# A change to a kernel

A Trainium2 kernel in raw Bass. Each change is traced through the code before it is run; then its result is given, and at the end why.

## The inputs

From the reference program:

~~~python
D_MODEL = 1024
BATCH = 1
SEQ = 512
DEPTH = 1
MLSTM_HEADS = 4
MLSTM_HEAD_DIM = D_MODEL // MLSTM_HEADS
MLSTM_WIDTH = MLSTM_HEADS * MLSTM_HEAD_DIM
MLSTM_CONV = 4
MLSTM_CHUNK = 128
ATTN_GROUPS = ((128, 1), (512, 4), (2048, 16))
ATTN_HEADS_PER_GROUP = 8
ATTN_HEAD_DIM = 64
ATTN_N_GROUPS = len(ATTN_GROUPS)
ATTN_HEADS = ATTN_N_GROUPS * ATTN_HEADS_PER_GROUP
ATTN_WIDTH = ATTN_HEADS * ATTN_HEAD_DIM
ATTN_OUT = ATTN_HEADS_PER_GROUP * ATTN_HEAD_DIM
ATTN_BLOCK = 128
N_BUCKETS = 32
MAX_DISTANCE = 2048
D_FF = -(-8 * D_MODEL // (3 * 256)) * 256
EPS = 1e-6
IN_SIZES = (MLSTM_WIDTH, MLSTM_WIDTH, MLSTM_WIDTH, 2 * MLSTM_HEADS, MLSTM_WIDTH,
            ATTN_WIDTH, ATTN_WIDTH, ATTN_WIDTH, 2 * D_MODEL)
IN_WIDTH = sum(IN_SIZES)
GLA_HEADS = 4
GLA_DK = 128
GLA_DV = 256
GLA_GATE_RANK = 16
GLA_TAU = 16.0
GLA_CHUNK = 64
NSA_HEADS = 8
NSA_GROUPS = 2
NSA_REP = NSA_HEADS // NSA_GROUPS
NSA_DH = 64
NSA_CMP_LEN = 32
NSA_CMP_STRIDE = 16
NSA_SLC_LEN = 64
def setup_inputs(seed=0):
    out = dict(first_inputs(seed))
    for name, value in second_inputs(seed + 1).items():
        if name != "x":
            out[name + "_2"] = value
    return out
def setup_inputs(seed=0):
    import zlib
    import numpy as np
    out = dict(_drawn_inputs(seed))
    spreads = {}
    factors = {'conv_b': 5.586, 'mlstm_norm_g': 4.632, 'nsa_cmp_pe_k_2': 29.98, 'norm_ffn_g': 3.435}
    for name, (base, spread) in spreads.items():
        noise = np.random.default_rng([zlib.crc32(name.encode()), seed]).standard_normal(out[name].shape)
        drawn = base * np.exp(spread * noise) if base else spread * noise
        out[name] = jnp.asarray(drawn.astype(out[name].dtype))
    for name, factor in factors.items():
        out[name] = (out[name] * factor).astype(out[name].dtype)
    return out
~~~

## The kernel

This version passes the check below. Parts that the changes do not touch are left out, as marked.

~~~python
# ... lines 1 to 3 stand in the diff
from contextlib import ExitStack
D = 1024
S = 512
DFF = 2816
NR = 3
# ... lines 9 to 14 stand in the diff
COLS = {}
_at = 0
for _name, _n in [("mix_g", 8), ("conv_w", 64), ("conv_b", 16), ("mnorm", 8), ("ffn_g", 8), ("final_g", 8),
                  ("pre2", 8), ("post2", 8), ("fpre2", 8), ("fpost2", 8), ("balpha", 4), ("glag", 2),
# ... lines 19 to 35 left out
              [("nq", 2), ("nq", 3), ("ks", 0), ("kw", 0), ("vs", 0), ("vw", 0)])]
def unit_order():
    u = []
# ... lines 39 to 50 stand in the diff
    def head(h, between):
        own = [("qm", 0), ("qm", 1), ("km", 0), ("km", 1), ("vm", 0), ("vm", 1)]
        if h == 0:
# ... lines 54 to 58 left out
    def pair(hp):
# ... lines 60 to 98 left out
UNITS = unit_order()
# ... lines 100 to 106 left out
NSA_PARTS = [(0, (0, 1)), (3, (0,)), (3, (1,)), (2, (0,)), (2, (1,)), (1, (0, 1))]
def lo_on_pool(i):
    return i % 2 == 1 and i > 1 and i != 7 and UNITS[i][0] in BUSY_DVE
def unit_of(name, j=0, k0=0):
# ... lines 111 to 116 stand in the diff
    def next(self, *name):
        self.n += self.by
        self.named(*name)
        return self.sem, self.by
    def named(self, *name):
        assert self.reached.setdefault(name, (self.sem, self.n)) == (self.sem, self.n), name
class Waits:
    def __init__(self, eng):
        self.eng, self.passed = eng, {}
    def wait_ge(self, sem, value):
        if sem is not None and self.passed.get(id(sem), 0) < value:
            self.passed[id(sem)] = value
            self.eng.wait_ge(sem, value)
# ... lines 130 to 132 left out
class Order:
    def __init__(self):
        self.ring, self.taken, self.turn = [0, 1, 2, 3], 0, 0
        self.holder, self.bank, self.before, self.later = {}, {}, {}, []
        self.turns_apart, self.fresh, self.steps = False, None, []
    def hold(self, bank, *key):
        self.bank[key], self.before[key] = bank, self.holder.get(bank)
        self.holder[bank] = key
    def sum_bank(self, *key):
        self.hold(self.ring[self.taken % len(self.ring)], *key)
        self.taken += 1
# ... lines 144 to 146 left out
    def none(self, *a):
# ... lines 148 to 154 left out
    decay = decay_exp = final_norm = gla_scores = gla_updates = gla_states = gla_outs = gla_scaled = gla_gated = none
    split_yg = compress_load = compress_blocks = compress = compress_out = none
    enter_nsa = nsa_scores = nsa_softmax = nsa_scale = nsa_turn = nsa_out = none
    nsa_exp = few_exp = attention_exp = rest_yb = none
# ... lines 159 to 164 stand in the diff
        self.e, self.work, self.points = e, list(work), points
        self.total, self.q, self.acc, self.done = 4 * sum(isinstance(x, int) for x in self.work), 0, 0, 0
# ... lines 167 to 191 left out
    def drain(self, last=False):
# ... lines 193 to 203 left out
def flush(e, turns=True):
    settle(e)
    now = sorted(e.later, key=lambda x: x[0] != "unit")
    e.later = []
    for what, i, part in now:
# ... lines 209 to 258 left out
def evict(e, i):
    e.evict(i)
    if UNITS[i][0] == "gr":
        e.fresh = i
    if UNITS[i][0] in PARTS or UNITS[i][:1] + UNITS[i][2:3] == ("down", 16):
        e.later.append(("unit", i, 1))
def unit(e, i):
    nk = UNITS[i][3]
    ahead(e, i)
    e.sum_bank("sum", i)
    if nk == 6:
        e.products(i, range(6))
    else:
        e.products(i, range(nk // 2))
        flush(e, not e.turns_apart)
        e.products(i, range(nk // 2, nk))
    flush(e, not e.turns_apart)
    evict(e, i)
def lead(e, a, norm, last=True):
    b, c = a + 1, a + 2
    if norm == "n3":
        return lead_two(e, a)
    for q in range(4):
        if q == 0:
            ahead(e, a)
            e.sum_bank("sum", a)
        if q == 3:
            e.turn_bank("mean", norm)
            e.mean(norm)
        e.products(a, range(2 * q, 2 * q + 2))
        if q % 2:
            flush(e)
        if q == 0:
            e.sum_bank("sum", b)
        e.products(b, range(2 * q, 2 * q + 2))
        if q % 2:
            flush(e)
    ahead(e, b)
    quarter(e, c, 0)
    quarter(e, c, 1)
    e.norm_root(norm)
    evict(e, a)
    flush_all(e)
    evict(e, b)
    quarter(e, c, 2)
    quarter(e, c, 3)
    if last:
        evict(e, c)
def lead_post(e, a):
    b, c, d = a + 1, a + 2, a + 3
    for i in (a, b, c):
        e.sum_bank("sum", i)
    for k in range(4):
        for i in (a, b, c):
            e.hi_products(i, k)
        for i in (a, b, c):
            e.lo_products(i, k)
    for i in (a, b, c):
        e.products(i, (4, 5))
    e.products(a, (6, 7))
    e.post_sum((3, 4, 5))
    ahead(e, b)
    e.post_sum((6, 7))
    e.products(b, (6, 7))
    e.products(c, (6, 7))
    ahead(e, c)
    quarter(e, d, 0)
    e.turn_bank("mean", "n5")
    e.mean("n5")
    quarter(e, d, 1)
    quarter(e, d, 2)
    e.norm_root("n5")
    evict(e, a)
    flush_all(e)
    evict(e, b)
    quarter(e, d, 3)
    evict(e, c)
    evict(e, d)
# ... lines 337 to 352 left out
    for norm in ("n3", "n4"):
# ... lines 354 to 413 left out
    e.turns_apart = True
# ... lines 415 to 432 left out
    e.turns_apart = False
# ... lines 434 to 437 left out
    at = 9
# ... lines 439 to 451 left out
        e.turns_apart = h < 3
# ... lines 453 to 456 left out
        e.turns_apart = False
# ... lines 458 to 481 left out
    at, e.turns_apart = unit_of("qa", 1), True
# ... lines 483 to 527 left out
    e.turns_apart = False
# ... lines 529 to 533 left out
def attention(e):
# ... lines 535 to 550 left out
    for j in range(8):
        unit(e, unit_of("out", j))
# ... lines 553 to 570 stand in the diff
        e.last_add(h, j)
        if j % 2:
            e.last_out(h, j // 2)
# ... lines 574 to 596 left out
    at = unit_of("small2")
# ... lines 598 to 634 left out
    last = GLA_UNITS[3][2]
# ... lines 636 to 666 left out
    at = unit_of("mg")
# ... lines 668 to 699 left out
    done = None
# ... lines 701 to 708 left out
        done = None
# ... lines 710 to 765 left out
def build(nc, xT_d, wst_d, con_d, col_d, relb_d, oh_d, wa2_d, w1_d, w2_d, out_d, scr_d, mx_d):
# ... lines 767 to 772 left out
    with ExitStack() as ctx:
        def sb(name, shape, dt=f32):
            return ctx.enter_context(nc.sbuf_tensor(name, shape, dt))
        XT = sb("XT", [128, 8, 512])
        HH = sb("HH", [128, 8, 512], r32)
        HL = sb("HL", [128, 8, 512], r32)
        AH = sb("AH", [128, 8, 512], r32)
        AL = sb("AL", [128, 8, 512], r32)
        RAW = sb("RAW", [128, NR, 1024])
        WH = sb("WH", [128, NW, 1024], r32)
        WL = sb("WL", [128, NW, 1024], r32)
# ... lines 784 to 787 left out
        PS = ctx.enter_context(nc.psum_tensor("PS", [128, 8, 512], f32))
        RB = sb("RB", [128, 512])[:, :]
        VT = sb("VT", [128, 512])
# ... lines 791 to 798 left out
        def at(*name):
            return reached[name] if counted else reached.get(name, (None, 0))
        counted = False
        unit_sum = signal("unit_sum")
        tokens_turned = signal("tokens_turned")
        weight_hi = signal("weight_hi")
        weight_lo = signal("weight_lo")
        weight_lo_pool = signal("weight_lo_pool")
        bank_read = signal("bank_read")
        pe_done = {n: signal("pe_" + n) for n in ("norm", "mlstm", "attn", "gla", "nsa")}
        act_done = {n: signal("act_" + n) for n in ("norm", "mlstm", "attn", "ffn", "gla", "nsa")}
        dve_done = {n: signal("dve_" + n) for n in ("norm", "mlstm", "attn", "ffn", "gla", "nsa")}
        pool_done = {n: signal("pool_" + n) for n in ("norm", "mlstm", "ffn", "gla")}
        raw_in = [signal(f"raw_in{i}", 16) for i in range(NR)]
# ... lines 813 to 819 left out
        V = A = T = G = S = Mute()
        def f(ap):
            return ap.bitcast(f32)
        def col(name, j=0, p0=0, p1=128, n=1):
            return COL[p0:p1, COLS[name] + j:COLS[name] + j + n]
# ... lines 825 to 830 left out
        def part(a, n):
            assert a + n <= 20224
            return AR[:, a:a + n]
        def parts(a, *sizes):
            out = []
            for n in sizes:
                out.append(part(a, n))
                a += n
            return out
        def rounded(a, n):
            return nc.alloc_sbuf_tensor_at(f"AR{a}", [128, n], r32, offset=AR_at + 4 * a)[:, :]
# ... lines 842 to 851 left out
        SLOT = [part(0, 4608), part(4608, 4608)]
# ... lines 853 to 857 left out
        r0, r1, r2, r3 = (x[0:4, :] for x in (r0, r1, r2, r3))
# ... lines 859 to 874 left out
        BLK = [part(0, 992), part(1024, 992)]
# ... lines 876 to 895 left out
        SN3 = MGN[:, 4096:8192].rearrange("p (j t) -> p j t", j=8)
        NS = [NS0, NS1]
# ... lines 898 to 906 stand in the diff
        TMP = {"post2": parts(nsa_at + 8192, 512, 512, 512, 512)}
        SRC = {"post2": NM3}
# ... lines 909 to 913 left out
        def moving(name, k0):
            if name in ("qm", "km", "vm", "if", "om", "qa", "ka", "va", "ga", "gb"):
                return HH, HL, "h1"
            if name in ("pa", "pb"):
                return AH, AL, {"pa": "ya", "pb": "yb"}[name]
            if name in ("out", "pg", "pn", "gate2", "up2"):
                return HH, HL, {"out": "mt", "pg": "yg", "pn": "yn", "gate2": "h4", "up2": "h4"}[name]
# ... lines 921 to 929 stand in the diff
        def norm_of(name):
            return {"h1": "n1", "h2": "n2", "h3": "n3", "h4": "n5"}[moving(name, 0)[2]]
        def gate_tile(i):
            name, j, k0, nk = UNITS[i]
# ... lines 934 to 957 left out
        def unit_tokens(i):
            name, j, k0, nk = UNITS[i]
# ... lines 960 to 970 left out
        class Sync(Order):
            def start(s):
# ... lines 973 to 978 left out
                S.dma_start(tab[0:32, :], relb_d).then_inc(*table_in.next("tab"))
                S.dma_start(oh[0:33, :], oh_d).then_inc(*table_in.next("oh"))
                s.load(3)
                s.load(4)
                n = CON["big"]
# ... lines 984 to 993 stand in the diff
                d.then_inc(*vector_out.next("vectors"))
            def load_max(s, hs):
                sp.wait_ge(*at("max_out"))
                for h in hs:
                    if h == 2:
                        sp.wait_ge(*at("gate_m"))
                    elif h == 3:
                        sp.wait_ge(*at("columns_turned"))
                    row = bass.AP(mx_d.tensor, mx_d.offset + 512 * h, [[0, 128], [1, 512]])
                    S.dma_start(MX[h], row).then_inc(*max_in[h].next("max", h))
            def enter_attention(s):
                sp.wait_ge(*at("vectors"))
                sp.wait_ge(*at("summed", 3, 3))
            def load_bias(s, hp):
                if hp > 1:
                    sp.wait_ge(*at("free", "qk", hp - 2, 3, 0))
                for i in (0, 1):
                    for g, a, n in ((2, 0, 128), (1, 128, 128), (0, 256, 256)):
                        src = bass.AP(scr_d.tensor, scr_d.offset + (g * 32 + 2 * hp + i) * 384, [[1, 128], [1, n]])
                        d = S.dma_start(BI[hp % 2][:, 512 * i + a:512 * i + a + n], src)
                        d.then_inc(*bias_in[hp % 2].next("bias", hp, i, g))
            def attention_softmax(s, hp, b):
# ... lines 1016 to 1022 stand in the diff
            def compress_load(s):
                sp.wait_ge(*at("across", 3, 1))
                for c in (0, 1):
                    S.dma_start(W1[c], w1_d[c]).then_inc(*w1_in.next("w1", c))
            def last_out(s, h, p):
                if p % 2 == 0:
                    sp.wait_ge(*at("x", "last", h, 2 * p))
                    sp.wait_ge(*at("x", "last", h, 2 * p + 1))
                    S.dma_start(half_of(out_d, h, p), half_of(XT, h, p)).then_inc(*out_done[0].next("out", h, p))
            def finish(s):
                sp.wait_ge(*at("out", 1, 2))
                sp.wait_ge(*at("out", 1, 3))
        class Tensor(Order):
# ... lines 1036 to 1039 left out
            def keep_warm(s, n):
                pe.wait_ge(*at("free", *s.holder[4]))
                for _ in range(n):
                    T.matmul(PS[:, 4, 0:256], ident(), con("ba", 0, 256), start=True, stop=True)
            def free(s, *key):
                if s.before[key]:
                    pe.wait_ge(*at("free", *s.before[key]))
            def products(s, i, ks):
                name, j, k0, nk = UNITS[i]
# ... lines 1049 to 1055 stand in the diff
                    pe.wait_ge(*at(x, "lo", k))
                    T.matmul(out, wh, XH[:, k, :], start=k == 0, stop=False)
                    T.matmul(out, wh, XL[:, k, :], start=False, stop=False)
                    m = T.matmul(out, wl, XH[:, k, :], start=False, stop=k == nk - 1)
                    if k == nk - 1:
                        m.then_inc(*unit_sum.next("unit", i))
# ... lines 1062 to 1080 stand in the diff
                pe.wait_ge(*at("con"))
                for n in two_sums(norm):
                    pe.wait_ge(*(at("sq", norm, 7) if n else at("acc", norm, 6 if len(two_sums(norm)) > 1 else 7)))
# ... lines 1084 to 1097 left out
            def spread(s, norm, what="spread", c=0, root=None):
# ... lines 1099 to 1105 left out
                t.then_inc(*pe_done["norm"].next(what, norm))
            def post_factor(s, name):
                s.spread(name, "factor")
            def last_products(s, h, p):
                b = s.bank["last", h, p]
                i = unit_of("last2", p // 2, LAST_K[0])
                s.free("last", h, p)
                pe.wait_ge(*at("lo", i))
                for n in range(4):
# ... lines 1115 to 1121 stand in the diff
                    m = T.matmul(out, wl, AH[:, 4 + k, hs], start=False, stop=n == 3)
                m.then_inc(*unit_sum.next("last", h, p))
# ... lines 1124 to 1145 left out
            def after(s, i, p):
# ... lines 1147 to 1155 left out
                else:
                    src, dst = unit_tokens(i)
# ... lines 1158 to 1400 left out
        class Scalar(Order):
            def start(s):
# ... lines 1403 to 1406 left out
                act.wait_ge(*at("col"))
# ... lines 1408 to 1415 left out
            def scaled_hi(s, x, X, j, src, g):
                t = A.activation(X[:, j, :], src, ACT.Copy, scale=g)
                t.then_inc(*act_done["norm"].next(x, "hi", j))
# ... lines 1419 to 1421 left out
                t = A.activation(sums(norm, n), src, ACT.Square, scale=scale)
                t.then_inc(*act_done["norm"].next("sq", norm, n))
# ... lines 1424 to 1433 stand in the diff
                act.wait_ge(*at("awake"))
                act.wait_ge(*at("col"))
                A.activation(RC[:, 14:15], RC[:, 12:13], ACT.Ln, bias=col("eps"))
            def norm_root(s, norm):
# ... lines 1438 to 1445 left out
                t.then_inc(*act_done["norm"].next("free", "spread", norm))
            def two_roots(s):
                act.wait_ge(*at("both_means"))
                A.activation(RB, RB, ACT.Ln).then_inc(*act_done["norm"].next("both_ln"))
# ... lines 1450 to 1457 left out
            def evict(s, i):
                name, j, k0, nk = UNITS[i]
                if name in ("om", "ga", "gb", "mg", "mn"):
                    act.wait_ge(*at("free", "sum", i))
                    x = gate_tile(i)
                    A.activation(x, x, ACT.Tanh, scale=0.5).then_inc(*act_done["attn"].next("tanh", i))
                elif name == "small2":
                    act.wait_ge(*at("free", "sum", i))
                    t = A.activation(gts[0:24, :], gts[0:24, :], ACT.Tanh, scale=0.5)
                    t.then_inc(*act_done["attn"].next("tanh", i))
                elif name == "out":
                    act.wait_ge(*at("free", "sum", i))
                    s.scaled_hi("h2", AH, j, XT[:, j, :], col("ffn_g", j))
                    s.square("n2", j, XT[:, j, :])
                elif name in ("gate", "gate2"):
                    act.wait_ge(*at("free", "sum", i))
                    x = ffn_tile(name, j, 0)
                    A.activation(x, x, ACT.Silu, scale=1.0).then_inc(*act_done["ffn"].next("silu", i))
                elif name in ("up", "up2"):
                    x, X, a = ("f", HH, j // 8 * 8) if name == "up" else ("f2", AH, j // 8 * 8)
                    act.wait_ge(*at("free", "sum", i))
                    t = A.activation(X[:, j - a, :], ffn_tile(name, j, 2), ACT.Copy, scale=1.0)
                    t.then_inc(*act_done["ffn"].next(f"{x}{a}", "hi", j - a))
                elif name == "out2":
                    act.wait_ge(*at("unit", i))
                    s.square("post2", j, PS[:, s.bank["sum", i], :])
            def after(s, i, p):
                name, j, k0, nk = UNITS[i]
# ... lines 1486 to 1499 left out
                elif name in ("pb", "pn"):
                    x, X, src = ("mt", HH, MG3) if name == "pb" else ("mt2", AH, NM3)
# ... lines 1502 to 1674 left out
        class Vector(Order):
            def start(s):
                V.memset(RC[:, 12:13], 0.0).then_inc(*dve_done["norm"].next("awake"))
                V.memset(VT[:, :], 0.0).then_inc(*dve_done["norm"].next("warm_tile"))
# ... lines 1679 to 1694 left out
            def scaled_lo(s, x, XH, XL, j, src, g):
                dve.wait_ge(*at(x, "hi", j))
                t = V.scalar_tensor_tensor(out=XL[:, j, :], in0=src, scalar=g, in1=f(XH[:, j, :]), op0=ALU.mult,
                                           op1=ALU.subtract)
                t.then_inc(*dve_done["norm"].next(x, "lo", j))
            def rest_of(s, x, XH, XL, j, src):
                dve.wait_ge(*at(x, "hi", j))
                t = V.tensor_tensor(XL[:, j, :], src, f(XH[:, j, :]), ALU.subtract)
                t.then_inc(*dve_done["norm"].next(x, "lo", j))
            def split(s, i):
                n = UNITS[i][3] * 128
                if lo_on_pool(i):
# ... lines 1707 to 1714 stand in the diff
                t.then_inc(*dve_done["norm"].next("free", "fold", norm))
            def two_means(s):
# ... lines 1717 to 1722 left out
                dve.wait_ge(*at("free", "sum", unit_of("up", 21)))
# ... lines 1724 to 1729 left out
            def post_sum(s, ns):
                for n in ns:
                    dve.wait_ge(*at("sq", "n5", n))
# ... lines 1733 to 1736 left out
            def scaled(s, i, dst, p0=0, p1=128, scale=None, view=None):
                src, rb = PS[p0:p1, s.bank["sum", i], :], RB[p0:p1, :]
                if view:
                    src, rb = view(src), view(rb)
                dve.wait_ge(*at("unit", i))
                dve.wait_ge(*at("free", "spread", norm_of(UNITS[i][0])))
                if scale is None:
                    return V.tensor_tensor(dst, src, rb, ALU.mult)
                return V.scalar_tensor_tensor(out=dst, in0=src, scalar=scale, in1=rb, op0=ALU.mult, op1=ALU.mult)
            def evict(s, i):
                name, j, k0, nk = UNITS[i]
# ... lines 1748 to 1761 left out
                elif name in ("qa", "ka", "va"):
                    hp, o = j % 4, (3 * (j // 4) + ("qa", "ka", "va").index(name)) * 512
                    s.slot_free(hp)
                    dst = unit_tokens(i)[0] if name == "va" else SLOT[hp % 2][:, o:o + 512]
                    scale, view = 0.125 if name == "qa" else None, by_time if j > 3 else None
                    s.scaled(i, by_residue(dst) if view else dst, 0, 128, scale, view).then_inc(*bank_read.next(*free))
                elif name in ("pa", "pg"):
                    gate = unit_of({"pa": "ga", "pg": "mg"}[name], j)
# ... lines 1770 to 1773 left out
                elif name in ("pb", "pn"):
                    gate, M = (unit_of("gb", j), MG3) if name == "pb" else (unit_of("mn", j), NM3)
# ... lines 1776 to 1788 left out
                elif name in ("up", "up2"):
                    x, XH, XL = ("f", HH, HL) if name == "up" else ("f2", AH, AL)
# ... lines 1791 to 1832 left out
                elif name in ("kc", "vc", "ks", "kw"):
                    dst = {"kc": NKC, "vc": NVC, "ks": NKS, "kw": NKW}[name]
# ... lines 1835 to 2142 left out
                t = V.scalar_tensor_tensor(out=yf[j], in0=PS[:, s.bank["on", h, j], :], scalar=col("glag", j),
                                           in1=rr[:, j * 512:(j + 1) * 512], op0=ALU.mult, op1=ALU.mult)
# ... lines 2145 to 2265 left out
                t = V.tensor_tensor(x, x, pair_of(PS[:, s.bank["last", h, p], :]), ALU.add)
# ... lines 2267 to 2290 left out
            def post_add(s, name, j):
                if j in ON_DVE[name]:
                    dve.wait_ge(*at("post", name, j))
                    V.tensor_tensor(XT[:, j, :], XT[:, j, :], TMP[name][j % 4], ALU.add).then_inc(
                        *dve_done["norm"].next("x", name, j))
        class Pool(Order):
            def start(s):
                G.memset(r3, 1.0).then_inc(*pool_done["mlstm"].next("gate_one"))
            def add_up(s, norm, n):
# ... lines 2300 to 2306 left out
                t.then_inc(*pool_done["norm"].next("acc", norm, n))
            def split(s, i):
                n = UNITS[i][3] * 128
                if not lo_on_pool(i):
# ... lines 2311 to 2318 stand in the diff
                    s.add_up("n3", j)
                    s.add_up("n4", j)
            def fold(s, norm):
                pool.wait_ge(*at("free", "fold", norm))
                t = G.tensor_tensor(RC[:, 0:4], RC[:, 0:4], col("nhalf", 0, n=4), ALU.pow)
                t.then_inc(*pool_done["norm"].next("root", norm))
            def evict(s, i):
                name, j, k0, nk = UNITS[i]
                if name in ("out", "out2"):
                    s.add_up({"out": "n2", "out2": "post2"}[name], j)
                elif name in ("gate", "gate2"):
                    pool.wait_ge(*at("free", "spread", norm_of(name)))
                    pool.wait_ge(*at("silu", i))
                    t = G.tensor_tensor(ffn_tile(name, j, 1), ffn_tile(name, j, 0), RB, ALU.mult)
                    t.then_inc(*pool_done["ffn"].next("silu2", i))
                elif name == "gk":
                    pool.wait_ge(*at("free", "sum", i))
                    pool.wait_ge(*at("decay_kd", j))
                    pool.wait_ge(*at(*(("free", "tokens", unit_of("gk", j - 1)) if j else ("turned", unit_of("small2")))))
                    G.tensor_tensor(kd, kx, EKD[j % 2], ALU.mult).then_inc(*pool_done["gla"].next("kd", j))
# ... lines 2339 to 2372 left out
        sp = pe = act = dve = pool = Waits(Mute())
        for engine in (Sync, Tensor, Scalar, Vector, Pool):
# ... lines 2375 to 2378 left out
        V, A, T, G, S = nc.vector, nc.scalar, nc.tensor, nc.gpsimd, nc.sync
        sp, act, pool, dve, pe = Waits(S), Waits(A), Waits(G), Waits(V), Waits(T)
# ... lines 2381 to 2396 left out
def constant_tables():
# ... lines 2398 to 2404 left out
    end = 16 * np.arange(31) + 31
# ... lines 2406 to 2428 left out
def pack_last(w, j):
    k0 = LAST_K[0]
# ... lines 2431 to 2456 left out
    order = unit_order()
    w = np.zeros((len(order), 128, 1024), np.float32)
    for i, (name, j, k0, nk) in enumerate(order):
# ... lines 2460 to 2527 left out
~~~

## The check

Each version is built for the chip and then run in the instruction-level simulator with its race detector on. The run must end, and the outputs must be finite and agree with the reference within bounds. A version can fail by a data race, a semaphore race, a deadlock, NaN or inf, wrong values, a read of memory that it has not written, or a refusal by the build. The simulator fills memory that was never written with NaN and refuses most reads of bytes that still belong to an earlier tile.

## Change 1, to the kernel above

~~~diff
--- before.py
+++ after.py
@@ -1,3 +1,4 @@
+import itertools
 import numpy as np
 import concourse.bass as bass
 from concourse import mybir
@@ -9,6 +10,11 @@
 NW = 3
 FFN_PARTS = [(0, 8), (8, 16), (16, 22)]
 LAST_K = (20, 8)
+PAIRED = ("",)
+PAIR_FROM = 6
+CHUNKS = ("a11", "a12", "s1", "a22", "s2", "s4", "s3")
+FORM = (0, 2, 4, 6, 5, 3, 1)
+LO_ON_POOL = (1, 2, 5, 6)
 WARM_START = 9
 EPS = 1e-6
 NEG = -1e30
@@ -39,12 +45,27 @@
     def add(name, j, k0=0, k=8):
         u.append((name, j, k0, k))
     def ffn(sfx):
+        def down(a, b, js):
+            for j in js:
+                add("down" + sfx, j, a, (b - a) if b < 22 or not sfx else LAST_K[0] - a)
+        behind = iter(())
         for a, b in FFN_PARTS:
             for t in range(a, b):
-                add("gate" + sfx, t)
-                add("up" + sfx, t)
-            for j in range(8):
-                add("down" + sfx, j, a, (b - a) if b < 22 or not sfx else LAST_K[0] - a)
+                if sfx not in PAIRED or t < PAIR_FROM:
+                    add("gate" + sfx, t)
+                    add("up" + sfx, t)
+                elif t % 2 == 0:
+                    for n in ("gate", "up"):
+                        add(n + sfx, t)
+                        add(n + sfx, t + 1)
+                        for x in itertools.islice(behind, 1):
+                            down(*x)
+            for x in behind:
+                down(*x)
+            if sfx in PAIRED and b < 22:
+                behind = iter([(a, b, (j,)) for j in range(8)])
+            else:
+                down(a, b, range(8))
         if sfx:
             for x in range(2):
                 add("last2", x, *LAST_K)
@@ -111,6 +132,44 @@
     return AT[(name, j, k0)]
 def turned_in(name):
     return 2 if name == "gk" else 1
+def pair_start(i):
+    name, j = UNITS[i][:2]
+    if name[-1] == "2":
+        return i - j % 2 if name in ("gate2", "up2") and "2" in PAIRED and j >= PAIR_FROM else None
+    return i - j % 2 if name in ("gate", "up") and "" in PAIRED and j >= PAIR_FROM else None
+def place_weights():
+    slot, before, holder, h = {}, {}, [None] * (2 * NW), 0
+    for i in range(len(UNITS)):
+        p = pair_start(i)
+        if p is None:
+            h += h % 2
+            chunks = [((i, None), (h, h + 1), ("unit", i))]
+        elif p == i:
+            chunks = [((i, c), (h + c,), ("prod", i, c)) for c in range(7)]
+        else:
+            continue
+        for key, at, reader in chunks:
+            at = [x % (2 * NW) for x in at]
+            slot[key] = at[0]
+            before[key] = [x for x in dict.fromkeys(holder[y] for y in at) if x]
+            for x in at:
+                holder[x] = reader
+            h += len(at)
+    return slot, before
+def place_raw():
+    order, user, slot, before = list(range(NR)), {}, {}, {}
+    for i, (name, j, k0, nk) in enumerate(UNITS):
+        x = order.pop(0)
+        order.append(x)
+        slot[i], before[i] = x, user.get(x, [])
+        p = pair_start(i)
+        if p is None:
+            user[x] = [("lo", i)]
+        else:
+            user[x] = [("lo", i, 4), ("lo", i, 5)] if p == i else [("lo", p, 2), ("lo", p, 6)]
+    return slot, before
+W_SLOT, W_BEFORE = place_weights()
+R_SLOT, R_BEFORE = place_raw()
 class Signal:
     def __init__(self, sem, reached, by=1):
         self.sem, self.reached, self.by, self.n = sem, reached, by, 0
@@ -159,6 +218,8 @@
     few_scores = few_softmax = few_scale = few_turn = few_out = keep_yn = split_yn = none
     post_factor = post_norm = post_next = post_add = post_sum = behind_root = finish = none
     keep_warm = none
+    pair_products = pair_keep = pair_held = pair_add = pair_silu = pair_hi = pair_lo = none
+    chunk_add = chunk_hi = chunk_lo = forms = forms_hi = forms_lo = none
     last_products = last_evict = last_fold = last_factor = last_norm = last_add = last_out = none
 class Fill:
     def __init__(self, e, work, points):
@@ -553,18 +614,90 @@
 def ffn(e, sfx, norm):
     e.enter_ffn(sfx)
     at = unit_of("gate" + sfx)
-    for a, b in FFN_PARTS:
-        n = 2 * (b - a)
-        if a == 0:
-            if norm == "n2":
-                lead(e, at, norm)
-                at, n = at + 3, n - 3
+    if norm == "n2":
+        lead(e, at, norm)
+        at += 3
+    else:
+        lead_post(e, at)
+        at += 4
+    if sfx in PAIRED:
+        return ffn_pairs(e, sfx, at)
+    end = unit_of("down" + sfx, 7, 16) + 1
+    for i in range(at, end):
+        unit(e, i)
+def pair_steps(at, end):
+    steps = []
+    for i in range(at, end):
+        nk, p = UNITS[i][3], pair_start(i)
+        if p == i:
+            steps += [("pair", i, c) for c in range(7)]
+        elif p is None and nk == 6:
+            steps.append(("unit", i, range(6)))
+        elif p is None:
+            steps += [("unit", i, range(nk // 2)), ("unit", i, range(nk // 2, nk))]
+    return steps
+def ffn_pairs(e, sfx, at):
+    end = unit_of("down" + sfx, 7, 16) + 1
+    steps = pair_steps(at, end)
+    done = {("unit", i): -1 for i in range(at)}
+    for n, (kind, i, x) in enumerate(steps):
+        done[("prod", i, x) if kind == "pair" else ("unit", i)] = n
+    beyond = min(end + 2, len(UNITS))
+    chunks = [(i, c) for i in range(at + 2, beyond) for c in ([None] if pair_start(i) is None else
+                                                              range(7) if pair_start(i) == i else [])]
+    for i in range(at + 5, min(end + 5, len(UNITS))):
+        e.load(i)
+    forms = [x for m in range(4) for x in ((e.forms, m), (e.forms_hi, m), (e.forms_lo, m))]
+    n_hi, n_add, pending, queue = 0, 0, [], []
+    for n, (kind, i, x) in enumerate(steps):
+        if kind == "pair":
+            if x in (0, 1, 2, 6):
+                e.sum_bank({0: "sum_z", 1: "sum", 2: "sum", 6: "sum_w"}[x], i + (x == 2))
+            e.pair_products(sfx, i, x)
+        else:
+            if x[0] == 0:
+                e.sum_bank("sum", i)
+            e.products(i, x)
+        now, queue = queue, []
+        for what, i2, y in now:
+            if what == "silu":
+                e.pair_silu(i2, y)
+            elif what == "hi":
+                e.pair_hi(i2, y)
+                queue.append(("lo", i2, y))
             else:
-                lead_post(e, at)
-                at, n = at + 4, n - 4
-        for i in range(at, at + n + 8):
-            unit(e, i)
-        at += n + 8
+                e.pair_lo(i2, y)
+        for y in pending:
+            e.chunk_lo(*y)
+        pending = []
+        while n_hi < len(chunks) and all(done[y] < n for y in W_BEFORE[chunks[n_hi]]):
+            while n_add < min(n_hi + 2, len(chunks)):
+                e.chunk_add(*chunks[n_add])
+                n_add += 1
+            e.chunk_hi(*chunks[n_hi])
+            pending.append(chunks[n_hi])
+            n_hi += 1
+        if n > 1 and forms:
+            f, m = forms.pop(0)
+            f(sfx, m)
+        if kind == "unit":
+            flush(e, not e.turns_apart)
+            if x[-1] == UNITS[i][3] - 1:
+                evict(e, i)
+        else:
+            gate = UNITS[i][0][0] == "g"
+            if x == 0:
+                e.pair_keep(i)
+            elif x == 4:
+                e.pair_held(i)
+            elif x > 4:
+                e.pair_add(i, x - 5)
+                queue.append(("silu" if gate else "hi", i, x - 5))
+    for y in pending:
+        e.chunk_lo(*y)
+    for y in chunks[n_hi:]:
+        e.chunk_hi(*y)
+        e.chunk_lo(*y)
 def last_norm(e, h, js):
     for j in js:
         e.last_norm(h, j)
@@ -898,9 +1031,33 @@
         QNL = [rounded(3072 + 512 * i, 512) for i in range(4)]
         QNH = [rounded(2240, 512), rounded(19456, 512)]
         KNH, KNL = ([rounded(a + 512 * n, 512) for n in range(2)] for a in (5120, 6144))
-        F1 = parts(3072, *[512] * 6)
+        F1 = parts(14336 if "" in PAIRED else 3072, *[512] * 6)
         OT2 = part(0, 4096).rearrange("p (j t) -> p j t", j=8)
-        F2 = parts(5632, *[512] * 6)
+        F2 = parts(0 if "2" in PAIRED else 5632, *[512] * 6)
+        TF = part(18432, 1792)
+        TH = {sfx: rounded(a, 7168) for sfx, a in (("", 0), ("2", 4096))}
+        TL = {sfx: rounded(a, 7168) for sfx, a in (("", 7168), ("2", 11264))}
+        def weight(X, i, k):
+            o = W_SLOT[i, None] * 512 + k * 128
+            return X[:, o // 1024, o % 1024:o % 1024 + 128]
+        def whole(X, i, n):
+            return X[:, W_SLOT[i, None] // 2, 0:n]
+        def chunk(X, i, c):
+            h = W_SLOT[i, c]
+            return X[:, h // 2, h % 2 * 512:h % 2 * 512 + 512]
+        def raw(i):
+            return RAW[:, R_SLOT[i], :]
+        def raw_chunk(i, c):
+            x, o = ((i, 0), (i, 512), (i + 1, 0), (i + 1, 512), (i, 0), (i, 512), (i + 1, 512))[c]
+            return raw(x)[:, o:o + 512]
+        GATE = parts(18432, 512, 512)
+        KEPT, HELD, UP = part(19456, 512), part(19968, 256), VT[:, :]
+        twice_held = bass.AP(HELD.tensor, HELD.offset, [list(HELD.ap[0]), [0, 2], [1, 256]])
+        def f_tiles(i):
+            name, j = UNITS[i][:2]
+            a = j // 8 * 8
+            on_h = (name[-1] == "2") == (a == 8)
+            return f"f2{a}" if name[-1] == "2" else f"f{a}", HH if on_h else AH, HL if on_h else AL, j - a
         SUMS = {"n1": parts(13836, *[512] * 8), "n2": [SS0[:, 0:512], SS0[:, 512:1024], SS1[:, 0:512]],
                 "n3": parts(0, 512, 512, 512), "n4": parts(1536, 512, 512, 512), "post2": parts(0, 512, 512, 512),
                 "last0": parts(9728, 512, 512, 512), "last1": parts(11264, 512, 512, 512)}
@@ -921,9 +1078,9 @@
             if name in ("gate", "up"):
                 return AH, AL, "h2"
             if name == "down":
-                return HH, HL, f"f{k0}"
+                return (AH, AL, "f8") if k0 == 8 and "" in PAIRED else (HH, HL, f"f{k0}")
             if name == "down2":
-                return AH, AL, f"f2{k0}"
+                return (HH, HL, "f28") if k0 == 8 and "2" in PAIRED else (AH, AL, f"f2{k0}")
             if name == "out2":
                 return AH, AL, "mt2"
             return AH, AL, "h3"
@@ -984,10 +1141,10 @@
                 S.dma_start(C[:, n:NCON], con_d[:, n:NCON]).then_inc(*con_rest_in.next("con_rest"))
             def load(s, i):
                 name, j, k0, nk = UNITS[i]
-                if i >= NR:
-                    sp.wait_ge(*at("lo", i - NR))
-                d = S.dma_start(RAW[:, i % NR, 0:nk * 128], wst_d[i, :, 0:nk * 128])
-                d.then_inc(*raw_in[i % NR].next("raw", i))
+                for key in R_BEFORE[i]:
+                    sp.wait_ge(*at(*key))
+                d = S.dma_start(raw(i)[:, 0:nk * 128], wst_d[i, :, 0:nk * 128])
+                d.then_inc(*raw_in[R_SLOT[i]].next("raw", i))
             def store_vectors(s):
                 sp.wait_ge(*at("free", "vector", 2))
                 d = S.dma_start(scr_d.rearrange("g h i -> h g i"), vecs[0:24, :].rearrange("p (g i) -> p g i", g=3))
@@ -1016,7 +1173,7 @@
                 if b == 3 and hp < 2:
                     s.load_bias(hp + 2)
             def enter_gla(s):
-                sp.wait_ge(*at("free", "sum", unit_of("gate", 0)))
+                sp.wait_ge(*at("free", "sum", unit_of("down", 0, 16)))
                 for g in LS_ROWS[:3]:
                     S.dma_start(wa2[g:g + 16, :], wa2_d).then_inc(*wa2_in.next("wa2", g))
                 S.dma_start(w2s, w2_d).then_inc(*w2_in.next("w2"))
@@ -1049,7 +1206,7 @@
                 XH, XL, x = moving(name, k0)
                 out = PS[:, s.bank["sum", i], :]
                 for k in ks:
-                    wh, wl = WH[:, i % NW, k * 128:(k + 1) * 128], WL[:, i % NW, k * 128:(k + 1) * 128]
+                    wh, wl = weight(WH, i, k), weight(WL, i, k)
                     if k == 0:
                         s.free("sum", i)
                         pe.wait_ge(*at("lo", i))
@@ -1062,19 +1219,37 @@
             def hi_products(s, i, k):
                 name, j, k0, nk = UNITS[i]
                 XH, XL, x = moving(name, k0)
-                out, o = PS[:, s.bank["sum", i], :], slice(k * 128, (k + 1) * 128)
+                out = PS[:, s.bank["sum", i], :]
                 if k == 0:
                     s.free("sum", i)
                     pe.wait_ge(*at("lo", i))
                 pe.wait_ge(*at(x, "hi", k))
-                T.matmul(out, WH[:, i % NW, o], XH[:, k, :], start=k == 0, stop=False)
-                T.matmul(out, WL[:, i % NW, o], XH[:, k, :], start=False, stop=False)
+                T.matmul(out, weight(WH, i, k), XH[:, k, :], start=k == 0, stop=False)
+                T.matmul(out, weight(WL, i, k), XH[:, k, :], start=False, stop=False)
             def lo_products(s, i, k):
                 name, j, k0, nk = UNITS[i]
                 XH, XL, x = moving(name, k0)
                 pe.wait_ge(*at(x, "lo", k))
-                T.matmul(PS[:, s.bank["sum", i], :], WH[:, i % NW, k * 128:(k + 1) * 128], XL[:, k, :], start=False,
-                         stop=False)
+                T.matmul(PS[:, s.bank["sum", i], :], weight(WH, i, k), XL[:, k, :], start=False, stop=False)
+            def pair_products(s, sfx, i, c):
+                key, o = {0: (("sum_z", i), 0), 1: (("sum", i), 0), 2: (("sum", i + 1), 256), 3: (("sum", i + 1), 0),
+                          4: (("sum_z", i), 256), 5: (("sum", i), 256), 6: (("sum_w", i), 0)}[c]
+                out = PS[:, s.bank[key], o:o + 256]
+                if c in (0, 1, 2, 6):
+                    s.free(*key)
+                elif c == 4:
+                    pe.wait_ge(*at("kept", i))
+                pe.wait_ge(*at("lo", i, c))
+                wh, wl = chunk(WH, i, c), chunk(WL, i, c)
+                for m in range(4):
+                    pe.wait_ge(*at("forms", "lo", sfx, m, 0))
+                    pe.wait_ge(*at("forms", "lo", sfx, m, 1))
+                    w, x = slice(128 * m, 128 * m + 128), 1792 * m + 256 * FORM[c]
+                    xh, xl = TH[sfx][:, x:x + 256], TL[sfx][:, x:x + 256]
+                    T.matmul(out, wh[:, w], xh, start=m == 0, stop=False)
+                    T.matmul(out, wh[:, w], xl, start=False, stop=False)
+                    t = T.matmul(out, wl[:, w], xh, start=False, stop=m == 3)
+                t.then_inc(*unit_sum.next("prod", i, c))
             def fold(s, norm):
                 b = s.bank["fold", norm]
                 s.free("fold", norm)
@@ -1115,7 +1290,7 @@
                     x, k = n // 2, n % 2
                     o, w = x * 256, (4 * (p % 2) + n) * 128
                     out, hs = PS[:, b, o:o + 256], slice(256 * h, 256 * h + 256)
-                    wh, wl = WH[:, i % NW, w:w + 128], WL[:, i % NW, w:w + 128]
+                    wh, wl = weight(WH, i, w // 128), weight(WL, i, w // 128)
                     pe.wait_ge(*at("f216", "lo", 4 + k))
                     T.matmul(out, wh, AH[:, 4 + k, hs], start=n == 0, stop=False)
                     T.matmul(out, wh, AL[:, 4 + k, hs], start=False, stop=False)
@@ -1424,10 +1599,38 @@
             def split(s, i):
                 n = UNITS[i][3] * 128
                 act.wait_ge(*at("raw", i))
-                if i >= NW:
-                    act.wait_ge(*at("unit", i - NW))
-                t = A.activation(WH[:, i % NW, 0:n], RAW[:, i % NR, 0:n], ACT.Copy, scale=1.0)
+                for key in W_BEFORE[i, None]:
+                    act.wait_ge(*at(*key))
+                t = A.activation(whole(WH, i, n), raw(i)[:, 0:n], ACT.Copy, scale=1.0)
                 t.then_inc(*weight_hi.next("hi", i))
+            def chunk_hi(s, i, c):
+                if c is None:
+                    return s.split(i)
+                act.wait_ge(*(at("raw", i + c // 3) if CHUNKS[c][0] == "a" else at("added", i, c)))
+                for key in W_BEFORE[i, c]:
+                    act.wait_ge(*at(*key))
+                t = A.activation(chunk(WH, i, c), raw_chunk(i, c), ACT.Copy, scale=1.0)
+                t.then_inc(*weight_hi.next("hi", i, c))
+            def forms_hi(s, sfx, m):
+                act.wait_ge(*at("forms", sfx, m))
+                t = A.activation(TH[sfx][:, 1792 * m:1792 * m + 1792], TF, ACT.Copy, scale=1.0)
+                t.then_inc(*act_done["ffn"].next("forms", "hi", sfx, m))
+            def pair_keep(s, i):
+                act.wait_ge(*at("prod", i, 0))
+                last = [x for x in range(i - 3, i) if pair_start(x) == x]
+                if last:
+                    act.wait_ge(*at("free", "sum", last[0]))
+                t = A.activation(KEPT[:, 0:256], PS[:, s.bank["sum_z", i], 0:256], ACT.Copy, scale=1.0)
+                t.then_inc(*act_done["ffn"].next("kept", i))
+            def pair_silu(s, i, n):
+                act.wait_ge(*at("free", "sum", i + n))
+                x = GATE[n]
+                A.activation(x, x, ACT.Silu, scale=1.0).then_inc(*act_done["ffn"].next("silu", i + n))
+            def pair_hi(s, i, n):
+                x, XH, XL, j = f_tiles(i + n)
+                act.wait_ge(*at("pair", i + n))
+                t = A.activation(XH[:, j, :], GATE[n], ACT.Copy, scale=1.0)
+                t.then_inc(*act_done["ffn"].next(x, "hi", j))
             def mean(s, norm):
                 if norm == "n4":
                     return
@@ -1707,8 +1910,95 @@
                     return
                 dve.wait_ge(*at("raw", i))
                 dve.wait_ge(*at("hi", i))
-                t = V.tensor_tensor(WL[:, i % NW, 0:n], RAW[:, i % NR, 0:n], f(WH[:, i % NW, 0:n]), ALU.subtract)
+                t = V.tensor_tensor(whole(WL, i, n), raw(i)[:, 0:n], f(whole(WH, i, n)), ALU.subtract)
                 t.then_inc(*weight_lo.next("lo", i))
+            def chunk_add(s, i, c):
+                if c in (None, 0, 1, 3):
+                    return
+                r1, r2 = raw(i), raw(i + 1)
+                if c == 2:
+                    dve.wait_ge(*at("raw", i + 1))
+                    t = V.tensor_tensor(r2[:, 0:512], r2[:, 0:512], r2[:, 512:1024], ALU.add)
+                elif c == 4:
+                    dve.wait_ge(*at("added", i, 2))
+                    dve.wait_ge(*at("lo", i, 0))
+                    t = V.tensor_tensor(r1[:, 0:512], r1[:, 0:512], r2[:, 0:512], ALU.subtract)
+                elif c == 5:
+                    dve.wait_ge(*at("added", i, 4))
+                    dve.wait_ge(*at("lo", i, 1))
+                    t = V.tensor_tensor(r1[:, 512:1024], r1[:, 512:1024], r1[:, 0:512], ALU.add)
+                else:
+                    dve.wait_ge(*at("added", i, 4))
+                    dve.wait_ge(*at("lo", i, 3))
+                    t = V.tensor_tensor(r2[:, 512:1024], r2[:, 512:1024], r1[:, 0:512], ALU.add)
+                t.then_inc(*dve_done["ffn"].next("added", i, c))
+            def chunk_lo(s, i, c):
+                if c is None:
+                    return s.split(i)
+                if c in LO_ON_POOL:
+                    return
+                dve.wait_ge(*at("hi", i, c))
+                t = V.tensor_tensor(chunk(WL, i, c), raw_chunk(i, c), f(chunk(WH, i, c)), ALU.subtract)
+                t.then_inc(*weight_lo.next("lo", i, c))
+            def forms(s, sfx, m):
+                g, b22 = "fpre2" if sfx else "ffn_g", VT[:, 0:256]
+                T0, T1, T2, T3, T4, T5, T6 = (TF[:, 256 * n:256 * n + 256] for n in range(7))
+                dve.wait_ge(*at("free", "spread", "n5" if sfx else "n2"))
+                if m:
+                    dve.wait_ge(*at("forms", "lo", sfx, m - 1, 0))
+                    dve.wait_ge(*at("forms", "lo", sfx, m - 1, 1))
+                def scaled(dst, j, a, b):
+                    return V.scalar_tensor_tensor(out=dst, in0=XT[:, j, a:b], scalar=col(g, j), in1=RB[:, a:b],
+                                                  op0=ALU.mult, op1=ALU.mult)
+                scaled(T0, m, 0, 256)
+                scaled(VT[:, 0:256], m, 256, 512)
+                t = scaled(TF[:, 512:1024], m + 4, 0, 512)
+                t.then_inc(*dve_done["ffn"].next("forms", "x", sfx, m))
+                dve.wait_ge(*at("forms", "x", sfx, m))
+                V.tensor_tensor(T1, T3, VT[:, 0:256], ALU.subtract)
+                t = V.tensor_tensor(T4, VT[:, 0:256], T0, ALU.subtract)
+                t.then_inc(*dve_done["ffn"].next("forms", "t1", sfx, m))
+                dve.wait_ge(*at("forms", "t1", sfx, m))
+                t = V.tensor_tensor(T5, T4, T3, ALU.subtract)
+                t.then_inc(*dve_done["ffn"].next("forms", "t2", sfx, m))
+                dve.wait_ge(*at("forms", "t2", sfx, m))
+                t = V.tensor_tensor(T6, T2, T5, ALU.add)
+                t.then_inc(*dve_done["ffn"].next("forms", sfx, m))
+            def forms_lo(s, sfx, m):
+                a = 1792 * m
+                dve.wait_ge(*at("forms", "hi", sfx, m))
+                t = V.tensor_tensor(TL[sfx][:, a:a + 1024], TF[:, 0:1024], f(TH[sfx][:, a:a + 1024]), ALU.subtract)
+                t.then_inc(*dve_done["ffn"].next("forms", "lo", sfx, m, 0))
+            def pair_held(s, i):
+                dve.wait_ge(*at("prod", i, 4))
+                dve.wait_ge(*at("kept", i))
+                t = V.tensor_tensor(HELD, PS[:, s.bank["sum_z", i], 256:512], KEPT[:, 0:256], ALU.add)
+                t.then_inc(*bank_read.next("free", "sum_z", i))
+            def pair_add(s, i, n):
+                name, j = UNITS[i + n][:2]
+                out, b = GATE[n] if name[0] == "g" else UP, s.bank["sum", i + n]
+                dve.wait_ge(*at("prod", i, 5 + n))
+                dve.wait_ge(*at("free", "sum_z", i))
+                if n == 0:
+                    t = V.tensor_tensor(KEPT[:, 256:512], PS[:, s.bank["sum", i + 1], 256:512], HELD, ALU.add)
+                    t.then_inc(*dve_done["ffn"].next("kept_2", i))
+                    dve.wait_ge(*at("kept_2", i))
+                    t = V.tensor_tensor(out, PS[:, b, :], KEPT, ALU.add)
+                else:
+                    t = V.tensor_tensor(HELD, PS[:, s.bank["sum_w", i], 0:256], HELD, ALU.add)
+                    t.then_inc(*bank_read.next("free", "sum_w", i))
+                    dve.wait_ge(*at("free", "sum_w", i))
+                    t = V.tensor_tensor(out.rearrange("p (x t) -> p x t", x=2),
+                                        PS[:, b, :].rearrange("p (x t) -> p x t", x=2), twice_held, ALU.add)
+                t.then_inc(*bank_read.next("free", "sum", i + n))
+                if name[0] == "u":
+                    dve.wait_ge(*at("free", "sum", i + n))
+                    dve.wait_ge(*at("silu", unit_of("gate" + name[2:], j)))
+                    t = V.tensor_tensor(GATE[n], GATE[n], UP, ALU.mult)
+                    t.then_inc(*dve_done["ffn"].next("pair", i + n))
+            def pair_lo(s, i, n):
+                x, XH, XL, j = f_tiles(i + n)
+                s.rest_of(x, XH, XL, j, GATE[n])
             def fold(s, norm):
                 dve.wait_ge(*at("folded", norm))
                 t = V.tensor_scalar(RC[:, 0:4], PS[:, s.bank["fold", norm], 0:4], EPS, None, ALU.add, ALU.bypass)
@@ -2311,8 +2601,22 @@
                     return
                 pool.wait_ge(*at("raw", i))
                 pool.wait_ge(*at("hi", i))
-                t = G.tensor_tensor(WL[:, i % NW, 0:n], RAW[:, i % NR, 0:n], f(WH[:, i % NW, 0:n]), ALU.subtract)
+                t = G.tensor_tensor(whole(WL, i, n), raw(i)[:, 0:n], f(whole(WH, i, n)), ALU.subtract)
                 t.then_inc(*weight_lo_pool.next("lo", i))
+            def chunk_lo(s, i, c):
+                if c is None:
+                    return s.split(i)
+                if c not in LO_ON_POOL:
+                    return
+                pool.wait_ge(*at("hi", i, c))
+                t = G.tensor_tensor(chunk(WL, i, c), raw_chunk(i, c), f(chunk(WH, i, c)), ALU.subtract)
+                t.then_inc(*weight_lo_pool.next("lo", i, c))
+            def forms_lo(s, sfx, m):
+                a = 1792 * m
+                pool.wait_ge(*at("forms", "hi", sfx, m))
+                t = G.tensor_tensor(TL[sfx][:, a + 1024:a + 1792], TF[:, 1024:1792],
+                                    f(TH[sfx][:, a + 1024:a + 1792]), ALU.subtract)
+                t.then_inc(*pool_done["ffn"].next("forms", "lo", sfx, m, 1))
             def after(s, i, p):
                 name, j, k0, nk = UNITS[i]
                 if name == "down":
~~~

### Trace

1. Hunks in order.
 - Constants: `PAIRED`, `PAIR_FROM = 6`, `CHUNKS`, `FORM`, `LO_ON_POOL = (1, 2, 5, 6)`.
 - `unit_order`: pairs of gate or up units from t = 6, with down units placed behind them.
 - `place_weights` gives WH/WL six half slots. `place_raw` gives RAW slots with the keys that free them.
 - `ffn_pairs`: the schedule of seven-product pairs.
 - Arena: F1 moves to 14336; TH, TL, TF, GATE, KEPT, HELD are new; UP is VT.
 - `moving`: down with k0 = 8 reads AH. `load` waits on `R_BEFORE`. `enter_gla` waits on the last down group.
 - Tensor: `pair_products`. Scalar: `chunk_hi`, `forms_hi`, `pair_keep`, `pair_silu`, `pair_hi`. Vector: `chunk_add`, `chunk_lo`, `forms`, `forms_lo`, `pair_held`, `pair_add`, `pair_lo`. Pool: `chunk_lo`, `forms_lo`.

2. Is the algebra right? In `chunk_add`, c=2 gives s1 = a21+a22, c=4 gives a11-s1, c=5 gives a12+a11-s1, and c=6 gives a22+a11-s1 = a11-a21. The forms are T0=b11, T1=b22-b12, T2=b21, T3=b22, T4=b12-b11, T5=T4-b22, T6=b21+T5. With `FORM` the products are a11·b11, a12·b21, s1·T4, a22·T6, s2·T5, s4·b22, s3·T1. HELD = P0+P4. The outputs P0+P1, HELD+P2+P5, HELD+P6+P3 and HELD+P6+P2 expand to the four correct blocks. The values agree.

3. PSUM: does c4 disturb c0 in the same bank? `start=m == 0` clears the bank's written bits, but c0 is complete by then, so no accumulation is lost. Scalar reads c0 from that bank; `pe.wait_ge(*at("kept", i))` stands before c4. The bank of unit i+1 takes c2 and c3 before `pair_add` waits for product 5. Each pair takes four banks (z, sum, sum, w), and c6 in w is apart from what `pair_add(i, 0)` reads. No collision is found.

4. Scratch reuse. TF is 18432..20224, under GATE, KEPT and HELD, but every product waits for all form lows, and those tiles are written only after products. KEPT's first half waits for `("free", "sum", last[0])`; `range(i - 3, i)` finds the previous pair at i-2, or at i-3 with a down between. AH is rewritten as f8 only after pair products, which follow the h2 units on PE. HH is rewritten as f16 only after U16's products; the eight f0 downs came before. F1 at 14336..17408 clears TL's end, 14336. Older holders of arena 0..14336 are left out.

5. RAW reuse. `place_raw` rotates, so slot = i % 3. For a pair (i, i+1), load i+3 takes unit i's slot and waits for `[("lo", i, 4), ("lo", i, 5)]`; load i+4 waits for lo 2 and lo 6. Who reads unit i's row? Chunks 0, 1, 4 and 5, and also the add for c=6: `V.tensor_tensor(r2[:, 512:1024], r2[:, 512:1024], r1[:, 0:512], ALU.add)`. That add reads r1[:, 0:512]. Does lo 4 or lo 5 imply that it has finished? lo 4 is on Vector; lo 5 is on Pool and waits only for hi 5. hi 5 on Scalar waits for `added` 5, not 6, plus the weight slot. So it depends on whether add 6 is queued on Vector before lo 4.

6. Schedule where a down precedes the pair. With even pair start h0, chunks 4 and 5 fall on the slots of the unit at h0-2 and h0-1, so both open in the same step. The loop then emits add 5, hi 4, add 6, hi 5, and lo 4 comes a step later. lo 4 follows add 6 on Vector's FIFO, so the load's wait covers the read. G6, preceded by a plain unit, closes the same way.

7. Schedule where no down intervenes. For part (0, 8) `behind` is empty, so the order is G6, U6, then G8 before the first down. U6 starts at h0+7: its chunk 4 takes the half of G6's c5, and its chunk 5 that of G6's c6. Let G6 c6 be step s. At step s, chunk 4 opens: `n_add < n_hi + 2` admits only add 5, then hi 4. At step s+1, pending emits lo 4, then add 6 is admitted, then hi 5. At step s+2, Pool gets lo 5. Vector's order is therefore lo 4, add 6.

8. Does another edge order add 6 before the load of gate 9 (up6 is i, gate9 is i+3)? Scalar's silu at step s+1 waits for an earlier Vector `pair_add`. hi 5 waits for add 5 and product (G6, 6). Pool's lo 5 waits for hi 5, and its form lows ended long before. Sync issues loads in order, and load gate8 waits on the previous pair. The wait that would cover it, lo 6, belongs to load gate10, or whichever unit is i+4, which comes later. No edge remains: the DMA write of RAW slot i % 3 and Vector's read of r1[:, 0:512] are unordered. The Trainium skill's overview says that engines have separate streams and meet only through semaphores. G8, following U6 directly, repeats it: its chunks 4 and 5 wait on U6's c5 and c6 in consecutive steps, and load up8 is exposed.

9. Likely timing: add 6 sits directly behind lo 4 and its waits are on Vector's own finished work, while lo 5 needs a Scalar and a Pool pass and the DMA has its start latency. The bytes would probably be read in time, so values should survive. A detector that follows ordering would still object.

10. Remaining places. The unit i+1 row is covered, since lo 6 follows add 6, which follows add 4 and lo 3. Weight chunk gating `done[y] < n` keeps PE and Scalar queues acyclic. `forms` waits for its own intermediates, and TF's reuse waits for both lows. GATE is rewritten only after `pair_lo`, which waits for hi. The final loop without `chunk_add` meets only plain units.

11. Weighing: numerics, PSUM and slots hold. The one open edge is at pairs U6 and G8, where a load may overwrite the row add 6 still reads. The forecast is a report of a data race on RAW; the remaining doubt is whether the detector counts an unordered pair that does not overlap in simulated time.

Verdict before the run: it fails with a data race (chance of passing: 30 in 100).

### Result

The version failed with a data race.

~~~text
RaceCondition: Single-core race (core 0)
WRITE(RAW) without proper synchronization with prior op READ(RAW) which is DVE instruction #649, but this WRITE is only synchronized with DVE instructions through #648. The current op is SDMA packets on HWDGE queue of SP (qSPDynamicHW) engines 0,1,2,3,4,5,6,7,8,9,10,11,12,13,14,15 (#163 on engine 0).
Prior Instruction I-4950 : DVE TensorTensor wait:S[weight_lo]>=86 out=[dt.float32@RAW_set+1536:[[3072, 128], [1, 512]]] in=[dt.float32@RAW_set+1536:[[3072, 128], [1, 512]], dt.float32@RAW_set:[[3072, 128], [1, 512]]] op=AluOpType.add  update:S[dve_ffn]++1
Current Instruction I-363 :  SP DMACopy wait:S[weight_lo_pool]>=47 out=[dt.float32@RAW_set:[[3072, 128], [1, 1024]]] in=[dt.float32@wst_set+16515072:[[1024, 128], [1, 1024]]] queue=qSPDynamicHW mode=Copy oob_is_err=True cce_op=AluOpType.bypass single_packet=False ant_dge_precooked=True  update:S[raw_in0]+=16
~~~

## Trying a fix

Steps 7 and 8 already found this fault. DVE instruction #649, I-4950, is the c=6 add reading `r1[:, 0:512]`. SP's I-363 writes that row, synchronized with DVE only through #648. `place_raw` lacks `("added", i, 6)`; this key supplies exactly that read's completion.

~~~diff
--- before.py
+++ after.py
@@ -167,5 +167,5 @@
             user[x] = [("lo", i)]
         else:
-            user[x] = [("lo", i, 4), ("lo", i, 5)] if p == i else [("lo", p, 2), ("lo", p, 6)]
+            user[x] = [("lo", i, 4), ("lo", i, 5), ("added", i, 6)] if p == i else [("lo", p, 2), ("lo", p, 6)]
     return slot, before
 W_SLOT, W_BEFORE = place_weights()
~~~

Each load that reuses a pair's first row now waits for the c=6 add as well as lo 4 and lo 5, so every reader of the row is ordered before the write. The add needs only `added` 4 and lo 3 of its own pair, neither of which needs the delayed load, so no cycle should form. The counts on `dve_ffn` come from Vector alone and in order. The remaining risk is a second race or overlap in the arena, whose older holders are left out. Chance of passing: 77 in 100.

The patched version passed the check.

The run confirms that the added wait removes the reported race and that no other fault shows; the patched version was not run on a chip. The patch cures the fault and gives up only the overlap of the refill with the c=6 add. The forecast's "needs only" counts the printed waits; the add also queues behind earlier Vector work. The second row needs no mending, since lo 6 follows the add.

## Why change 1 failed

A RAW slot may be refilled only after all its readers, and an add that writes another row counts as a reader too. The rule comes from the message and the code. Before the change, `load` waited for `at("lo", i - NR)`: a row was read only by its unit's hi and lo splits, and lo waits for hi, so that one key covered both. On a chip the load could overwrite the row early and spoil chunk s3 (not run).

The trace in hindsight. The forecast before the run was right. Step 7 decided it, and step 8 ruled out the other edges. The message settles the doubt of step 11: the checker counts the unordered pair.

Step 8 has one slip, "load gate10": for U6 the unit i+4 is the first down, since G8 and G9 are i+2 and i+3 and one down follows them. The hedge in the same sentence covers it, and the argument stands.

Step 4 rests on left-out lines for older holders of the arena. Step 9's timing is a guess that no run shows. The second exposed pair that step 8 named, G8, has the wait in the patched version too, because the key is added for each pair start.

To carry over. When a buffer's release is a short list of its readers' semaphores, list every instruction that reads it, those that write elsewhere included, and check in each schedule that every such read has a listed increment ordered after it.
